# Input RMS statistics computed from the transposed input, with the load of x moved later and the first slots of the input phase rescheduled

A Trainium2 kernel in raw Bass, reviewed for correctness before it was run.

## The reference

~~~python
import jax, jax.numpy as jnp
from jax import lax
import numpy as np
D_MODEL = 2048
BATCH = 1
SEQ = 256
DEPTH = 2
CHUNK = 64
RMS_EPS = 1e-6
A_HEAD_DIM = 64
A_HEADS = (D_MODEL // 2) // A_HEAD_DIM
A_KV_HEADS = A_HEADS // 4
A_Q_PER_KV = A_HEADS // A_KV_HEADS
A_WIDTH = A_HEADS * A_HEAD_DIM
A_KV_WIDTH = A_KV_HEADS * A_HEAD_DIM
WINDOW = 128
WIN_CHUNKS = WINDOW // CHUNK
BAND = WIN_CHUNKS * CHUNK
GMLP_BLOCK = 128
B_GROUP_DIM = 128
B_GROUPS = (D_MODEL // 2) // B_GROUP_DIM
B_WIDTH = B_GROUPS * B_GROUP_DIM
HYB_IN_WIDTH = A_WIDTH + 2 * A_KV_WIDTH + 2 * B_WIDTH
HYB_MIX_WIDTH = A_WIDTH + B_WIDTH
C_HEAD_DIM = 128
C_HEADS = D_MODEL // C_HEAD_DIM
C_WIDTH = C_HEADS * C_HEAD_DIM
SB_QBLOCK = 128
FFN_HIDDEN = ((8 * D_MODEL // 3 + 255) // 256) * 256
N_EVEN = (DEPTH + 1) // 2
N_ODD = DEPTH // 2
kernel_name = "hybrid_swa_gmlp_stickbreaking_encoder"
def rms_norm(x, w):
    xf = x.astype(jnp.float32)
    y = xf * lax.rsqrt(jnp.mean(xf * xf, axis=-1, keepdims=True) + RMS_EPS)
    return (y * w.astype(jnp.float32)).astype(x.dtype)
def alibi_slopes(n_heads):
    return jnp.asarray(2.0 ** (-8.0 * np.arange(1, n_heads + 1) / n_heads), dtype=jnp.float32)
def sliding_window_sink_attention(q, k, v, q_norm_w, k_norm_w, sinks):
    b, s = q.shape[0], q.shape[1]
    nc = s // CHUNK
    qf = rms_norm(q, q_norm_w).astype(jnp.float32) * (A_HEAD_DIM ** -0.5)
    kf = rms_norm(k, k_norm_w).astype(jnp.float32)
    vf = v.astype(jnp.float32)
    qc = qf.reshape(b, nc, CHUNK, A_KV_HEADS, A_Q_PER_KV, A_HEAD_DIM)
    def band(t):
        tc = t.reshape(b, nc, CHUNK, A_KV_HEADS, A_HEAD_DIM)
        tp = jnp.pad(tc, ((0, 0), (WIN_CHUNKS - 1, 0), (0, 0), (0, 0), (0, 0)))
        return jnp.concatenate([tp[:, o:o + nc] for o in range(WIN_CHUNKS)], axis=2)
    kb, vb = band(kf), band(vf)
    logits = jnp.einsum('bnqhgd,bnkhd->bnhgqk', qc, kb)
    qi = jnp.arange(CHUNK)
    ki = jnp.arange(BAND)
    dist = jnp.abs(qi[:, None] - ki[None, :] + (WIN_CHUNKS - 1) * CHUNK).astype(jnp.float32)
    slopes = alibi_slopes(A_HEADS).reshape(A_KV_HEADS, A_Q_PER_KV, 1, 1)
    key_pos = (jnp.arange(nc)[:, None] - (WIN_CHUNKS - 1)) * CHUNK + ki[None, :]
    valid = (key_pos >= 0)[:, None, None, None, :]
    logits = jnp.where(valid, logits - slopes * dist, -jnp.inf)
    sink = sinks.astype(jnp.float32).reshape(A_KV_HEADS, A_Q_PER_KV, 1, 1)
    m = jnp.maximum(jnp.max(logits, axis=-1, keepdims=True), sink)
    p = jnp.exp(logits - m)
    probs = p / (jnp.sum(p, axis=-1, keepdims=True) + jnp.exp(sink - m))
    o = jnp.einsum('bnhgqk,bnkhd->bnqhgd', probs, vb)
    return o.reshape(b, s, A_WIDTH)
def spatial_gating(u, g, gate_norm_w, w_spatial, b_spatial):
    b, s = u.shape[0], u.shape[1]
    nb = s // GMLP_BLOCK
    u = jax.nn.gelu(u).reshape(b, nb, GMLP_BLOCK, B_GROUPS, B_GROUP_DIM)
    g = rms_norm(jax.nn.gelu(g).reshape(b, s, B_GROUPS, B_GROUP_DIM), gate_norm_w)
    g = g.reshape(b, nb, GMLP_BLOCK, B_GROUPS, B_GROUP_DIM)
    idx = jnp.arange(GMLP_BLOCK) // CHUNK
    chunk_causal = idx[None, :] <= idx[:, None]
    ws = jnp.where(chunk_causal[None], w_spatial, 0.0).astype(g.dtype)
    gate = jnp.einsum('gij,bnjgc->bnigc', ws, g) + b_spatial.T.astype(g.dtype)[:, :, None]
    return (u * gate).reshape(b, s, B_WIDTH)
def stick_breaking_attention(q, k, v):
    b, s = q.shape[0], q.shape[1]
    qf = q.astype(jnp.float32) * (C_HEAD_DIM ** -0.5)
    kf = k.astype(jnp.float32)
    vf = v.astype(jnp.float32)
    outs = []
    for i in range(s // SB_QBLOCK):
        q0, q1 = i * SB_QBLOCK, (i + 1) * SB_QBLOCK
        z = jnp.einsum('bqhd,bkhd->bhqk', qf[:, q0:q1], kf[:, :q1])
        mask = (q0 + jnp.arange(SB_QBLOCK))[:, None] > jnp.arange(q1)[None, :]
        log_beta = jax.nn.log_sigmoid(z)
        log_keep = jnp.where(mask, jax.nn.log_sigmoid(-z), 0.0)
        later = lax.cumsum(log_keep, axis=3, reverse=True) - log_keep
        w = jnp.where(mask, jnp.exp(log_beta + later), 0.0)
        outs.append(jnp.einsum('bhqk,bkhd->bqhd', w, vf[:, :q1]))
    return jnp.concatenate(outs, axis=1).reshape(b, s, C_WIDTH)
def swiglu(h, w_gate, w_up, w_down):
    return (jax.nn.silu(h @ w_gate) * (h @ w_up)) @ w_down
def setup_inputs(seed: int = 0) -> dict:
    key = jax.random.key(seed)
    ks = jax.random.split(key, 20)
    nrm = lambda k, shape, scale: jax.random.normal(k, shape, jnp.float32) * scale
    return {
        "x": nrm(ks[0], (BATCH, SEQ, D_MODEL), 1.0),
        "mixer_norm_w": 1.0 + nrm(ks[1], (DEPTH, D_MODEL), 0.02),
        "ffn_norm_w": 1.0 + nrm(ks[2], (DEPTH, D_MODEL), 0.02),
        "w_ffn_gate": nrm(ks[3], (DEPTH, D_MODEL, FFN_HIDDEN), D_MODEL ** -0.5),
        "w_ffn_up": nrm(ks[4], (DEPTH, D_MODEL, FFN_HIDDEN), D_MODEL ** -0.5),
        "w_ffn_down": nrm(ks[5], (DEPTH, FFN_HIDDEN, D_MODEL), FFN_HIDDEN ** -0.5),
        "hyb_w_in": nrm(ks[6], (N_EVEN, D_MODEL, HYB_IN_WIDTH), D_MODEL ** -0.5),
        "hyb_q_norm_w": 1.0 + nrm(ks[7], (N_EVEN, A_HEAD_DIM), 0.02),
        "hyb_k_norm_w": 1.0 + nrm(ks[8], (N_EVEN, A_HEAD_DIM), 0.02),
        "hyb_sinks": nrm(ks[9], (N_EVEN, A_HEADS), 0.5),
        "hyb_gate_norm_w": 1.0 + nrm(ks[10], (N_EVEN, B_GROUPS, B_GROUP_DIM), 0.02),
        "hyb_w_spatial": nrm(ks[11], (N_EVEN, B_GROUPS, GMLP_BLOCK, GMLP_BLOCK), GMLP_BLOCK ** -0.5),
        "hyb_b_spatial": 1.0 + nrm(ks[12], (N_EVEN, B_GROUPS, GMLP_BLOCK), 0.02),
        "hyb_w_out": nrm(ks[13], (N_EVEN, HYB_MIX_WIDTH, D_MODEL), HYB_MIX_WIDTH ** -0.5),
        "sb_w_qkv": nrm(ks[14], (N_ODD, D_MODEL, 3 * C_WIDTH), D_MODEL ** -0.5),
        "sb_w_out": nrm(ks[15], (N_ODD, C_WIDTH, D_MODEL), C_WIDTH ** -0.5),
    }
def reference(x, mixer_norm_w, ffn_norm_w, w_ffn_gate, w_ffn_up, w_ffn_down,
              hyb_w_in, hyb_q_norm_w, hyb_k_norm_w, hyb_sinks, hyb_gate_norm_w,
              hyb_w_spatial, hyb_b_spatial, hyb_w_out, sb_w_qkv, sb_w_out):
    b, s, _ = x.shape
    a_split = [A_WIDTH, A_WIDTH + A_KV_WIDTH, A_WIDTH + 2 * A_KV_WIDTH,
               A_WIDTH + 2 * A_KV_WIDTH + B_WIDTH]
    for layer in range(DEPTH):
        j = layer // 2
        h = rms_norm(x, mixer_norm_w[layer])
        if layer % 2 == 0:
            proj = h @ hyb_w_in[j]
            q, k, v, u, g = jnp.split(proj, a_split, axis=-1)
            q = q.reshape(b, s, A_HEADS, A_HEAD_DIM)
            k = k.reshape(b, s, A_KV_HEADS, A_HEAD_DIM)
            v = v.reshape(b, s, A_KV_HEADS, A_HEAD_DIM)
            attn = sliding_window_sink_attention(q, k, v, hyb_q_norm_w[j], hyb_k_norm_w[j], hyb_sinks[j])
            sgu = spatial_gating(u, g, hyb_gate_norm_w[j], hyb_w_spatial[j], hyb_b_spatial[j])
            mixed = jnp.concatenate([attn.astype(x.dtype), sgu.astype(x.dtype)], axis=-1) @ hyb_w_out[j]
        else:
            qkv = (h @ sb_w_qkv[j]).reshape(b, s, 3, C_HEADS, C_HEAD_DIM)
            o = stick_breaking_attention(qkv[:, :, 0], qkv[:, :, 1], qkv[:, :, 2])
            mixed = o.astype(x.dtype) @ sb_w_out[j]
        x = x + mixed
        h = rms_norm(x, ffn_norm_w[layer])
        x = x + swiglu(h, w_ffn_gate[layer], w_ffn_up[layer], w_ffn_down[layer])
    return x
_drawn_inputs = setup_inputs
def setup_inputs(seed=0):
    import zlib
    import numpy as np
    out = dict(_drawn_inputs(seed))
    spreads = {}
    factors = {'mixer_norm_w': 2.754,
     'ffn_norm_w': 3.141,
     'hyb_q_norm_w': 8.0,
     'hyb_k_norm_w': 8.0,
     'hyb_sinks': 7.168,
     'hyb_gate_norm_w': 7.041,
     'hyb_b_spatial': 6.128}
    for name, (base, spread) in spreads.items():
        noise = np.random.default_rng([zlib.crc32(name.encode()), seed]).standard_normal(out[name].shape)
        drawn = base * np.exp(spread * noise) if base else spread * noise
        out[name] = __import__('jax').numpy.asarray(drawn.astype(out[name].dtype))
    for name, factor in factors.items():
        out[name] = (out[name] * factor).astype(out[name].dtype)
    return out
~~~

## The kernel before

This version passed the check below.

Parts that the change does not touch are left out, as marked.

~~~python
from contextlib import ExitStack
import numpy as np
import concourse.bass as bass
import concourse.mybir as mybir
from concourse.alu_op_type import AluOpType as ALU
F32 = mybir.dt.float32
F32R = mybir.dt.float32r
ACTF = mybir.ActivationFunctionType
AX = mybir.AxisListType
P = 128
SEQ = 256
D = 2048
TT = SEQ // P
KT = D // P
CH = 512
FFN = 5632
FK = FFN // P
EPS = 1e-6
A_DIM, A_HEADS, A_KV = 64, 16, 4
A_PER = A_HEADS // A_KV
A_W, A_KVW = A_HEADS * A_DIM, A_KV * A_DIM
CHUNK = 64
B_GROUPS, B_DIM = 8, 128
B_W = B_GROUPS * B_DIM
C_DIM, C_HEADS = 128, 16
GRP = CH // P
IN_W = A_W + 2 * A_KVW + 2 * B_W
FULL = [4] * (KT // 4)
DOWN = [4] * 5 + [2, 2] + [4] * 5
PHASES = [
# ... lines 31 to 33 left out
RING = 4
class Phase:
# ... lines 36 to 51 left out
    def tiles(self, s):
        q = s % self.per_chunk
        n = self.unit_tiles[q // 2] // 2
        return sum(self.unit_tiles[: q // 2]) + (q % 2) * n, n
def make_phases():
    out, unit0, chunk0, turn0 = [], 0, 0, 0
    for n in range(len(PHASES)):
        ph = Phase(n, unit0, chunk0, turn0)
        out.append(ph)
        unit0 += ph.count * ph.units
        if ph.name not in ("out", "down"):
            chunk0 += ph.count * ph.chunks
        turn0 += ph.count * ph.turns
    return out
PH = make_phases()
BLOCKS = 2 * A_KV
BLOCK0 = 22
IN_END = PH[0].slots
def block_start(n):
    return BLOCK0 + 4 * n
IN_TURNS = sorted(
    [(12, "k"), (21, "q0"), (29, "q1"), (44, "gate0"), (48, "mix0"), (IN_END, "gate1"), (IN_END + 4, "mix1")]
    + [(block_start(n) + 4, f"p{n}") for n in range(BLOCKS)]
    + [(block_start(n) + 5, f"o{n}") for n in range(BLOCKS)]
)
IN_TURN = {name: k for k, (_, name) in enumerate(IN_TURNS)}
ROOT = {name: n for n, name in enumerate(["x", "k", "q0", "q1", "g0", "g1", "ffn0", "mix1", "ffn1"])}
SLOPES = [float(np.float32(2.0 ** (-8.0 * (h + 1) / A_HEADS))) for h in range(A_HEADS)]
def roots_per(name):
    return {"x": TT, "k": TT * A_KV, "q0": TT * 8, "q1": TT * 8, "g0": TT * GRP, "g1": TT * GRP}.get(name, TT)
def tails(n, i, first, s, ahead):
    ph, t = PH[n], s - ahead
    out = []
    if not first:
        out.append((ph, i - 1, t + ph.slots))
    elif n:
        out.append((PH[n - 1], PH[n - 1].count - 1, t + PH[n - 1].slots))
    if t >= 0:
        out.append((ph, i, t))
    return out
LOG_EXP_SET = 6
RESIDUAL = {1: (0, 1, "ffn0"), 3: (1, 2, "mix1"), 5: (2, 3, "ffn1"), 7: (3, None, None)}
def diagonal(ap):
    return ap.rearrange("p (b k) -> p b k", b=3)[:, 0:3:2, :]
def build(nc, x, xT, normw, w_gate, w_up, w_down, w_in, qkw, sinks, gnw, ws, bs, w_out0, w_qkv, w_out1,
          ident, dist, tri, strict, out):
    es = ExitStack()
    with es:
        def sem(name):
            return es.enter_context(nc.semaphore(name))
        def sb(name, shape, dt=F32, ctx=None):
            return (ctx or es).enter_context(nc.sbuf_tensor(name, shape, dt))
# ... lines 104 to 128 left out
        with ExitStack() as c0:
# ... lines 130 to 141 left out
            with ExitStack() as c1:
                xT_raw = sb("xT_raw", [P, KT, SEQ], F32, c1)
            att = sb("att", [P, 2, A_PER * SEQ], F32, c0)
            gs = sb("gs", [P, TT, CH], F32, c0)
            us = sb("us", [P, TT, CH], F32, c0)
            pT = sb("pT", [P, 2, CH], F32, c0)
        with ExitStack() as c2:
            hT_hi = sb("hT_hi", [P, FK, SEQ], F32R, c2)
            hT_lo = sb("hT_lo", [P, FK, SEQ], F32R, c2)
            hid = sb("hid", [P, TT, CH], F32, c2)
        with ExitStack() as c3:
            m1_hi = sb("m1_hi", [P, KT, SEQ], F32R, c3)
            m1_lo = sb("m1_lo", [P, KT, SEQ], F32R, c3)
            qk1 = sb("qk1", [P, TT, CH], F32, c3)
            v1 = sb("v1", [P, TT, CH], F32, c3)
            qT1 = sb("qT1", [P, GRP, SEQ], F32, c3)
            kT1 = sb("kT1", [P, GRP, SEQ], F32, c3)
            zs = sb("zs", [P, 2, 2, 3 * P], F32, c3)
            soft = sb("soft", [P, 2, 2, 3 * P], F32, c3)
            work = sb("work", [P, 2, 2, 3 * P], F32, c3)
        acc = es.enter_context(nc.psum_tensor("acc", [P, 2, TT, CH], F32))
        turn = es.enter_context(nc.psum_tensor("turn", [P, 2 * CH], F32))
        zb = es.enter_context(nc.psum_tensor("zb", [P, 2 * CH], F32))
        xt_landed = [sem(f"xt_landed{q}") for q in range(4)]
        nw_landed = sem("nw_landed")
        x_landed = sem("x_landed")
        small_landed = sem("small_landed")
        cleared = sem("cleared")
        raw_landed = [sem(f"raw_landed{q}") for q in range(RING)]
        xt_hi = sem("xt_hi")
        xt_lo = sem("xt_lo")
        hi_ready = sem("hi_ready")
        lo_ready = sem("lo_ready")
        products_done = sem("products_done")
        acc_read = sem("acc_read")
        turned = sem("turned")
        act_took = sem("act_took")
        dve_took = sem("dve_took")
        x_added = sem("x_added")
        kept = sem("kept")
        squared = sem("squared")
        root_var, root_log, root_y = sem("root_var"), sem("root_log"), sem("root_y")
        dve_chain = sem("dve_chain")
        scale_ready = sem("scale_ready")
# ... lines 186 to 196 left out
        SMALL = [(ident_sb[:], ident), (tri_sb[:], tri), (strict_sb[:], strict), (dist_sb[:], dist),
# ... lines 198 to 208 left out
        IN_COLS = [A_W, 0, CH, g_col, u_col, g_col + CH, u_col + CH]
# ... lines 210 to 223 left out
        def _(sp):
            for n, ph in enumerate(PH):
                def unit(i, u):
                    c, k = u // len(ph.unit_tiles), u % len(ph.unit_tiles)
# ... lines 228 to 233 left out
                for u in range(ph.units):
                    if n == 0 and u < 4:
                        sp.dma_start(xT_raw[:, 4 * u:4 * u + 4, :], xT[:, 4 * u:4 * u + 4, :]).then_inc(xt_landed[u], 16)
                    unit(0, u)
                if ph.count > 1:
                    with sp.Fori(1, ph.count) as i:
                        for u in range(ph.units):
                            unit(i, u)
        @block.gpsimd
        def _(pool):
            nc.gpsimd.memset(wsT[CHUNK:P, :, 0:CHUNK], 0.0).then_inc(cleared, 1)
            pool.wait_ge(cleared, 1)
            nc.gpsimd.memset(ones_sb[:], 1.0).then_inc(cleared, 1)
            pool.wait_ge(hi_ready, 5)
            for dst, src in SMALL:
                pool.dma_start(dst, src).then_inc(small_landed, 16)
            last = PH[-1]
            base = 2 * D // CH * 3
            def store(i):
                pool.wait_ge(x_added, base + 2 * i + 2)
                pool.dma_start(out.rearrange("(t p) d -> p t d", p=P)[:, :, bass.ds(i * CH, CH)],
                               x_sb[:, :, bass.ds(i * CH, CH)]).then_inc(stored, 16)
            for i in range(last.count):
                store(i)
            pool.wait_ge(stored, 16 * last.count)
        @block.scalar
        def _(act):
            loaded = [None]
            def log_and_exp():
                if loaded[0] != LOG_EXP_SET:
                    act.add_instruction(mybir.InstLoadActFuncSet(name=nc.get_next_instruction_name(), ins=[], outs=[],
                                                                 engine=mybir.EngineType.Activation, act_func_set_id=LOG_EXP_SET))
                loaded[0] = LOG_EXP_SET
            def other_table():
                loaded[0] = None
            act.dma_start(normw_sb[:], normw).then_inc(nw_landed, 16)
            def half(ph, i, s):
                if ph is PH[0] and s < 8 and s % 2 == 0:
                    q = s // 2
                    act.wait_ge(xt_landed[q], 16)
                    if q == 0:
                        act.wait_ge(nw_landed, 16)
                    for k in range(4 * q, 4 * q + 4):
                        ins = nc.scalar.activation(xT_hi[:, k, :], xT_raw[:, k, :], ACTF.Copy, scale=normw_sb[:, 0, k:k + 1])
# ... lines 278 to 280 left out
                if s % 2 == 0:
                    act.wait_ge(raw_landed[u % RING], 16 * (ph.unit0 // RING + i * (ph.units // RING) + u // RING + 1))
                if ph is not PH[0] or s >= RING:
                    act.wait_ge(products_done, 2 * (ph.half(i, s) - RING) + 2)
                k = (s % 2) * nk
                nc.scalar.activation(w_hi[:, s % RING, 0:nk, :], raw[:, u % RING, k:k + nk, :], ACTF.Copy).then_inc(hi_ready, 1)
            def take_hi(K, dst, src, scale=None):
                act.wait_ge(turned, K + 1)
                for n, (d, s) in enumerate(zip(dst, src)):
                    if scale is None:
# ... lines 291 to 294 left out
            def take_root(name):
                r, n = ROOT[name], roots_per(name)
                log_and_exp()
                act.wait_ge(root_var, r + 1)
                nc.scalar.activation(log[:, 0:n], var[:, 0:n], ACTF.Ln).then_inc(root_log, 1)
                act.wait_ge(root_log, r + 1)
                nc.scalar.activation(root[:, 0:n], log[:, 0:n], ACTF.Exp, scale=-0.5).then_inc(root_y, 1)
            def residual(ph, i, t):
                before, row, name = RESIDUAL[PH.index(ph)]
                if row is None:
                    return
                if t == ph.slots:
                    for tt in range(TT):
                        act.wait_ge(x_added, 2 * (before * (D // CH) + i) + tt + 1)
                        nc.scalar.activation(zb[:, tt * CH:(tt + 1) * CH], fresh(ph)[:, tt, :], ACTF.Square,
                                             accum_out=squares[:, tt, bass.ds(i, 1)]).then_inc(squared, 1)
                if t == ph.slots + 1:
                    take_hi(ph.turn(i), [xT_hi[:, bass.ds(i * 4 + k, 1), :] for k in range(4)],
                            [turn[:, k * SEQ:(k + 1) * SEQ] for k in range(4)],
                            [normw_sb[:, row, bass.ds(i * 4 + k, 1)] for k in range(4)])
                if t == ph.slots + 2:
                    nc.scalar.activation(x_sb[:, :, bass.ds(i * CH, CH)], fresh(ph)[:, :, :], ACTF.Copy).then_inc(kept, 1)
                    if isinstance(i, int) and i == ph.count - 1:
                        take_root(name)
            def in_work(t):
                ph = PH[0]
                if t in (3, 4):
                    if t == 3:
                        act.wait_ge(x_landed, 16)
                    else:
                        act.wait_ge(squared, 1)
                    nc.scalar.activation(qT[:, :, :].rearrange("p h t -> p (h t)"), x_sb[:, t - 3, :], ACTF.Square,
                                         accum_out=squares[:, t - 3, 0:1]).then_inc(squared, 1)
                if t == 5:
                    take_root("x")
                if t == 9:
                    act.wait_ge(acc_read, 2)
                    nc.scalar.activation(sq[:, :, 0:A_KVW], kv[:, :, 0:A_KVW], ACTF.Square).then_inc(a_squared, 1)
                    take_root("k")
                if t == 10:
                    for tt in range(TT):
                        src = kv[:, tt, A_KVW:].rearrange("p (h o d) -> p h o d", h=A_KV, o=1)
                        for o in range(2):
                            ins = nc.scalar.activation(v2[:, tt, :, o, :], src[:, :, 0, :], ACTF.Copy)
                    ins.then_inc(v_ready, 1)
                if t == 12:
                    act.wait_ge(scale_ready, 1)
                    take_hi(ph.turn(0, IN_TURN["k"]), [kT[:, 0:2, :].rearrange("p h t -> p (h t)")], [turn[:, 0:CH]], [qkw_sb[:, 1:2]])
                for b in range(2):
                    if t == 17 + 8 * b:
                        act.wait_ge(acc_read, 2 * (b + 1) + 2)
                        nc.scalar.activation(sq[:, :, :], qs[:, :, :], ACTF.Square).then_inc(a_squared, 1)
                    if t == 18 + 8 * b:
                        take_root(f"q{b}")
                    if t == 21 + 8 * b:
                        take_hi(ph.turn(0, IN_TURN[f"q{b}"]), [qT[:, 4 * b:4 * b + 2, :].rearrange("p h t -> p (h t)")],
                                [turn[:, 0:CH]], [qkw_sb[:, 2:3]])
                for b in range(2):
                    o = 16 * b
                    if t == 33 + o:
                        act.wait_ge(acc_read, 2 * (3 + 2 * b) + 2)
                        nc.scalar.activation(gs[:, :, :], gs[:, :, :], ACTF.Gelu_apprx_tanh).then_inc(g_gelu, 1)
                        other_table()
                    if t == 34 + o:
                        act.wait_ge(g_gelu, b + 1)
                        nc.scalar.activation(sq[:, :, :], gs[:, :, :], ACTF.Square).then_inc(a_squared, 1)
                    if t == 35 + o:
                        take_root(f"g{b}")
                    if t == 41 + o:
                        act.wait_ge(acc_read, 2 * (4 + 2 * b) + 2)
                        nc.scalar.activation(us[:, :, :], us[:, :, :], ACTF.Gelu_apprx_tanh).then_inc(u_gelu, 1)
                        other_table()
                    if t == (44, 58)[b]:
                        K = ph.turn(0, IN_TURN[f"gate{b}"])
                        act.wait_ge(turned, K + 1)
                        for g in range(GRP):
                            ins = nc.scalar.activation(sq[:, 1, g * P:(g + 1) * P], turn[:, CH + g * P:CH + (g + 1) * P],
# ... lines 372 to 376 left out
                for n in range(BLOCKS):
                    s, g, T = block_start(n), n // 2, n % 2
                    W = P * (T + 1)
                    if t == s + 2:
                        log_and_exp()
                        act.wait_ge(top_ready, n + 1)
                        for j in range(A_PER):
                            a = att[:, n % 2, j * W:(j + 1) * W]
                            nc.scalar.activation(a, a, ACTF.Exp, bias=neg_top[:, j:j + 1], accum_out=sums[:, j:j + 1])
                        nc.scalar.activation(sink_e[:, :], sink_e[:, :], ACTF.Exp).then_inc(exp_done, 1)
                    if t == s + 4:
                        w = CH if T else CH // 2
# ... lines 389 to 394 left out
            def up_work(ph, i, t):
                if t == 9:
                    act.wait_ge(acc_read, 2 * ph.chunk(i, 0) + 2)
                    nc.scalar.activation(hid[:, :, :], hid[:, :, :], ACTF.Silu).then_inc(silu_done, 1)
                    other_table()
                if t == ph.slots + 1:
                    take_hi(ph.turn(i), [hT_hi[:, bass.ds(4 * i, 4), :]], [turn[:, :].rearrange("p (k t) -> p k t", k=4)])
            def qkv_work(ph, g, t):
# ... lines 403 to 407 left out
                for p in range(2):
                    n = 2 * g + p
                    if t == 18 + p:
                        act.wait_ge(z_done, n + 1)
                        nc.scalar.activation(zs[:, p], zv, ACTF.Copy).then_inc(z_copied, 1)
                    if t == 19 + 2 * p:
                        act.wait_ge(z_copied, n + 1)
                        nc.scalar.activation(work[:, p], zs[:, p], ACTF.Abs).then_inc(z_abs, 1)
                    if t == 20 + p:
                        act.wait_ge(z_abs, n + 1)
                        nc.scalar.activation(work[:, p], work[:, p], ACTF.Exp, scale=-1.0).then_inc(z_exp, 1)
                    if t == 20 + 2 * p:
                        act.wait_ge(z_exp, n + 1)
                        nc.scalar.activation(work[:, p], work[:, p], ACTF.Ln, bias=1.0).then_inc(z_log, 1)
                    if t == 23 + 2 * p:
                        act.wait_ge(diff_ready, n + 1)
                        nc.scalar.activation(work[:, p], work[:, p], ACTF.Exp).then_inc(w_exp, 1)
                    if t == 25 + 2 * p:
                        take_hi(ph.turn(g, 2 + p), [m1_hi[:, bass.ds(4 * g + 2 * p, 2), :]],
                                [turn[:, 0:CH].rearrange("p (h t) -> p h t", h=2)])
            def between(ph, i, t):
                if ph.name == "in":
                    in_work(t)
                elif ph.name == "up":
                    up_work(ph, i, t)
                elif ph.name == "qkv":
                    qkv_work(ph, i, t)
                else:
                    residual(ph, i, t)
            for n, ph in enumerate(PH):
                def iteration(i, first):
                    for s in range(ph.slots):
                        half(ph, i, s)
                        if n == 0 and s == 2:
                            act.dma_start(x_sb[:], x.rearrange("(t p) d -> p t d", p=P)).then_inc(x_landed, 16)
                        for work_of in tails(n, i, first, s, 2):
                            between(*work_of)
                iteration(0, True)
                if ph.count > 1:
                    with act.Fori(1, ph.count) as i:
                        iteration(i, False)
        @block.vector
        def _(dve):
            links = [0]
            def link(ins):
                links[0] += 1
                ins.then_inc(dve_chain, 1)
                dve.wait_ge(dve_chain, links[0])
            def half(ph, i, s):
                if ph is PH[0] and s < 8 and s % 2 == 0:
                    q = s // 2
                    dve.wait_ge(xt_hi, q + 1)
                    for k in range(4 * q, 4 * q + 4):
                        ins = nc.vector.scalar_tensor_tensor(out=xT_lo[:, k, :], in0=xT_raw[:, k, :], scalar=normw_sb[:, 0, k:k + 1],
                                                             in1=f32(xT_hi[:, k, :]), op0=ALU.mult, op1=ALU.subtract)
                    ins.then_inc(xt_lo, 1)
                _, nk = ph.tiles(s)
                k = (s % 2) * nk
                dve.wait_ge(hi_ready, ph.half(i, s) + 1)
                nc.vector.tensor_tensor(w_lo[:, s % RING, 0:nk, :], raw[:, (s // 2) % RING, k:k + nk, :],
                                        f32(w_hi[:, s % RING, 0:nk, :]), ALU.subtract).then_inc(lo_ready, 1)
            def evacuate(ph, i, c, dst, const=None):
                for tt in range(TT):
# ... lines 471 to 476 left out
                    ins.then_inc(acc_read, 1)
            def give_var(name, sums_in, width):
                n = roots_per(name)
                if sums_in is not None:
# ... lines 481 to 484 left out
                    link(nc.vector.tensor_reduce(dst, sums_in, AX.X, ALU.add))
                nc.vector.tensor_scalar(var[:, 0:n], var[:, 0:n], 1.0 / width, EPS, ALU.mult, ALU.add).then_inc(root_var, 1)
            def refine(name, dst=None):
                n = roots_per(name)
# ... lines 489 to 502 left out
            def take(K, dst, src, scale=None):
# ... lines 504 to 506 left out
                else:
                    nc.vector.tensor_scalar(dst, src, scale, None, ALU.mult).then_inc(dve_took, 1)
            def leave(ph, i, c):
                if ph.name == "in":
# ... lines 511 to 513 left out
                elif ph.name == "qkv":
                    if c == 0:
                        evacuate(ph, i, c, qk1, C_DIM ** -0.5)
                    else:
                        evacuate(ph, i, c, (qk1, v1)[c - 1])
                elif ph.name == "up":
                    if c == 0:
                        evacuate(ph, i, c, hid)
                        return
                    dve.wait_ge(silu_done, ph.layer * ph.count + i + 1)
                    for tt in range(TT):
                        dve.wait_ge(products_done, 2 * ph.last_half(i, 1) + tt + 1)
                        nc.vector.scalar_tensor_tensor(out=hid[:, tt, :], in0=acc[:, 1, tt, :], scalar=rstd[:, tt:tt + 1],
                                                       in1=hid[:, tt, :], op0=ALU.mult, op1=ALU.mult).then_inc(acc_read, 1)
                else:
                    before, row, _ = RESIDUAL[PH.index(ph)]
                    if before and row is None:
                        dve.wait_ge(kept, 4 * before)
                    elif before:
                        dve.wait_ge(kept, 4 * before + i)
                    elif not (isinstance(i, int) and i == 0):
                        dve.wait_ge(kept, i)
                    for tt in range(TT):
                        dve.wait_ge(products_done, 2 * ph.last_half(i, 0) + tt + 1)
                        xs = x_sb[:, tt, bass.ds(i * CH, CH)]
                        dst = xs if row is None else fresh(ph)[:, tt, :]
                        nc.vector.tensor_tensor(dst, acc[:, 0, tt, :], xs, ALU.add).then_inc(x_added, 1)
            def residual(ph, i, t):
                before, row, name = RESIDUAL[PH.index(ph)]
                if row is None:
                    return
                if t == ph.slots + 1:
                    take_lo(ph.turn(i), [xT_lo[:, bass.ds(i * 4 + k, 1), :] for k in range(4)],
                            [turn[:, k * SEQ:(k + 1) * SEQ] for k in range(4)],
                            [xT_hi[:, bass.ds(i * 4 + k, 1), :] for k in range(4)],
                            [normw_sb[:, row, bass.ds(i * 4 + k, 1)] for k in range(4)])
                if isinstance(i, int) and i == ph.count - 1:
                    if t == ph.slots + 2:
                        dve.wait_ge(squared, TT + 2 * (before + 1) * (D // CH))
                        give_var(name, squares[:, :, :], D)
                    if t == ph.slots + 3:
                        refine(name, rstd[:, :])
            def in_work(t):
                ph = PH[0]
                if t == 5:
                    dve.wait_ge(squared, TT)
                    give_var("x", squares[:, :, 0:1], D)
                if t == 6:
                    refine("x", rstd[:, :])
                if t == 7:
                    dve.wait_ge(small_landed, 16 * len(SMALL))
                    nc.vector.tensor_scalar(qkw_sb[:, 2:3], qkw_sb[:, 0:1], A_DIM ** -0.5, None, ALU.mult).then_inc(scale_ready, 1)
                if t == 9:
                    dve.wait_ge(a_squared, 1)
                    give_var("k", sq[:, :, 0:A_KVW].rearrange("p t (h d) -> p t h d", h=A_KV), A_DIM)
                if t == 10:
                    refine("k")
                if t == 11:
                    for tt in range(TT):
                        for o in range(2):
                            ins = nc.vector.tensor_tensor(
                                k2[:, tt, :, o, :], kv[:, tt, 0:A_KVW].rearrange("p (h d) -> p h d", h=A_KV),
                                root[:, tt * A_KV:(tt + 1) * A_KV].unsqueeze(2).to_broadcast([P, A_KV, A_DIM]), ALU.mult)
                    ins.then_inc(k_ready, 1)
                if t == 12:
                    take(ph.turn(0, IN_TURN["k"]), kT[:, 2:4, :].rearrange("p h t -> p (h t)"), turn[:, CH:2 * CH], qkw_sb[:, 1:2])
                for b in range(2):
                    o = 8 * b
                    if t == 18 + o:
                        dve.wait_ge(a_squared, 2 + b)
                        give_var(f"q{b}", sq[:, :, :].rearrange("p t (h d) -> p (t h) d", d=A_DIM), A_DIM)
                    if t == 19 + o:
                        refine(f"q{b}")
                    if t == 20 + o:
                        q = qs[:, :, :].rearrange("p t (h d) -> p (t h) d", d=A_DIM)
                        nc.vector.tensor_tensor(q, q, root[:, 0:16].unsqueeze(2).to_broadcast([P, 16, A_DIM]),
                                                ALU.mult).then_inc(q_ready, 1)
                    if t == 21 + o:
                        take(ph.turn(0, IN_TURN[f"q{b}"]), qT[:, 4 * b + 2:4 * b + 4, :].rearrange("p h t -> p (h t)"),
                             turn[:, CH:2 * CH], qkw_sb[:, 2:3])
                for b in range(2):
                    o = 16 * b
                    if t == 35 + o:
                        dve.wait_ge(a_squared, 4 + b)
                        give_var(f"g{b}", sq[:, :, :].rearrange("p t (h d) -> p (t h) d", d=B_DIM), B_DIM)
                    if t == 36 + o:
                        refine(f"g{b}")
# ... lines 601 to 618 left out
                    if t == (45, 59)[b]:
                        dve.wait_ge(act_took, ph.turn(0, IN_TURN[f"gate{b}"]) + 1)
                        nc.vector.tensor_tensor(us[:, 1, :], us[:, 1, :], sq[:, 1, :], ALU.mult).then_inc(mix_ready, 1)
                    if t == (48, 60)[b]:
                        k = 8 + 4 * b
                        take_lo(ph.turn(0, IN_TURN[f"mix{b}"]), [m0_lo[:, k:k + 4, :].rearrange("p k t -> p (k t)")],
                                [turn[:, :]], [m0_hi[:, k:k + 4, :].rearrange("p k t -> p (k t)")])
                for n in range(BLOCKS):
                    s, g, T = block_start(n), n // 2, n % 2
                    W = P * (T + 1)
# ... lines 629 to 637 left out
                    if t == s + 1:
# ... lines 639 to 642 left out
                        nc.vector.tensor_tensor(sink_e[:, :], sk, top[:, :], ALU.subtract)
                        nc.vector.tensor_scalar(neg_top[:, :], top[:, :], -1.0, None, ALU.mult).then_inc(top_ready, 1)
                    if t == s + 3:
                        dve.wait_ge(exp_done, n + 1)
                        link(nc.vector.tensor_tensor(sums[:, :], sums[:, :], sink_e[:, :], ALU.add))
                        link(nc.vector.reciprocal(inv[:, :], sums[:, :]))
                        nc.vector.tensor_tensor(a, a, inv[:, :].unsqueeze(2).to_broadcast([P, A_PER, W]), ALU.mult).then_inc(p_ready, 1)
                    if t == s + 4:
                        if T:
# ... lines 652 to 663 left out
            def qkv_work(ph, g, t):
# ... lines 665 to 669 left out
                for p in range(2):
                    n = 2 * g + p
                    if t == 21 + 2 * p:
                        dve.wait_ge(z_log, n + 1)
                        nc.vector.scalar_tensor_tensor(out=soft[:, p], in0=zs[:, p], scalar=0.0, in1=work[:, p],
                                                       op0=ALU.max, op1=ALU.add).then_inc(soft_made, 1)
                        dve.wait_ge(soft_made, n + 1)
                        for h in range(2):
# ... lines 678 to 683 left out
                    if t == 24 + 2 * p:
                        dve.wait_ge(w_exp, n + 1)
                        for h in range(2):
                            d = diagonal(work[:, p, h])
                            ins = nc.vector.scalar_tensor_tensor(out=d, in0=d, scalar=1.0,
                                                                 in1=strict_sb[:, :].unsqueeze(1).to_broadcast([P, 2, P]),
                                                                 op0=ALU.min, op1=ALU.mult)
                        ins.then_inc(w_ready, 1)
                    if t == 25 + 2 * p:
                        at = (slice(None), bass.ds(4 * g + 2 * p, 2), slice(None))
                        take_lo(ph.turn(g, 2 + p), [m1_lo[at]], [turn[:, 0:CH].rearrange("p (h t) -> p h t", h=2)], [m1_hi[at]])
            def between(ph, i, t):
                if ph.name == "in":
                    in_work(t)
                elif ph.name == "up":
                    up_work(ph, i, t)
                elif ph.name == "qkv":
                    qkv_work(ph, i, t)
                else:
                    residual(ph, i, t)
            for n, ph in enumerate(PH):
                def iteration(i, first):
                    for s in range(ph.slots):
                        for w, j, t in tails(n, i, first, s, 2):
                            if t and t % w.per_chunk == 0 and t <= w.slots:
                                leave(w, j, t // w.per_chunk - 1)
                        half(ph, i, s)
                        for work_of in tails(n, i, first, s, 2):
                            between(*work_of)
                iteration(0, True)
                if ph.count > 1:
                    with dve.Fori(1, ph.count) as i:
                        iteration(i, False)
            leave(PH[-1], PH[-1].count - 1, 0)
        @block.tensor
        def _(pe):
            def stationary_ready(n, s):
                ph = PH[n]
                if n == 0:
                    pe.wait_ge(xt_lo, s // 2 + 1)
                    return
                prev = PH[n - 1]
                k0, nk = ph.tiles(s)
                if n == 1:
                    K = prev.turn(0, IN_TURN[f"o{2 * s + 1}" if s < 4 else f"mix{(s - 4) // 2}"])
                elif n == 5:
                    K = prev.turn(s // 2, 2 + s % 2)
                else:
                    K = prev.turn((k0 + nk - 1) // 4)
                pe.wait_ge(dve_took, K + 1)
            def accumulator_free(n, i, c, tt, first):
# ... lines 735 to 738 left out
                elif ph.name in ("out", "down"):
                    if first:
                        i0, c0 = {1: (0, 6), 3: (PH[2].count - 1, 0), 5: (PH[4].count - 1, 2), 7: (PH[6].count - 1, 0)}[n]
                        pe.wait_ge(acc_read, 2 * PH[n - 1].chunk(i0, c0) + tt + 1)
                    else:
                        pe.wait_ge(x_added, 2 * (RESIDUAL[n][0] * (D // CH) + i - 1) + tt + 1)
# ... lines 745 to 748 left out
                elif not first:
                    pe.wait_ge(acc_read, 2 * ph.chunk(i - 1, 2 if ph.chunks == 3 and c == 0 else c) + tt + 1)
            def half(n, i, s, first):
                ph = PH[n]
# ... lines 753 to 758 left out
                for tt in range(TT):
# ... lines 760 to 762 left out
                    for k in range(nk):
# ... lines 764 to 766 left out
                        nc.tensor.matmul(dst, h, wl, start=False, stop=False)
                        ins = nc.tensor.matmul(dst, l, wh, start=False, stop=q == ph.per_chunk - 1 and k == nk - 1)
                    ins.then_inc(products_done, 1)
            def turn_free(K):
                if isinstance(K, int) and K == 0:
                    return
                pe.wait_ge(act_took, K)
                pe.wait_ge(dve_took, K)
            def turn_tiles(K, tiles):
                turn_free(K)
                for at, src in tiles:
                    ins = nc.tensor.transpose(turn[:, at:at + P], src, ident_sb[:, :])
                ins.then_inc(turned, 1)
            def turn_chunk(K, src):
                turn_tiles(K, [(k * SEQ + tt * P, src[:, tt, k * P:(k + 1) * P]) for k in range(4) for tt in range(TT)])
            def residual(ph, i, t):
                before, row, _ = RESIDUAL[PH.index(ph)]
                if row is not None and t == ph.slots + 1:
                    pe.wait_ge(x_added, 2 * (before * (D // CH) + i) + 2)
                    turn_chunk(ph.turn(i), fresh(ph))
            def in_work(t):
                ph = PH[0]
                if t == 12:
                    pe.wait_ge(small_landed, 16 * len(SMALL))
                    pe.wait_ge(cleared, 2)
                    pe.wait_ge(k_ready, 1)
                    turn_tiles(ph.turn(0, IN_TURN["k"]),
                               [(h * SEQ + tt * P, k2[:, tt, h].rearrange("p o d -> p (o d)")) for h in range(A_KV) for tt in range(TT)])
                for b in range(2):
                    if t == 21 + 8 * b:
                        pe.wait_ge(q_ready, b + 1)
                        turn_chunk(ph.turn(0, IN_TURN[f"q{b}"]), qs)
                    if t == (44, 56)[b]:
                        pe.wait_ge(g_ready, b + 1)
                        turn_free(ph.turn(0, IN_TURN[f"gate{b}"]))
                        for tt in range(TT):
                            for g in range(GRP):
                                ins = nc.tensor.matmul(turn[:, tt * CH + g * P:tt * CH + (g + 1) * P], wsT[:, GRP * b + g, :],
                                                       gs[:, tt, g * P:(g + 1) * P], start=True, stop=True)
                        ins.then_inc(turned, 1)
# ... lines 807 to 809 left out
                for n in range(BLOCKS):
                    s, g, T = block_start(n), n // 2, n % 2
                    W = P * (T + 1)
                    if t == s:
                        K = ph.turn(0, IN_TURN["q0" if g < 2 else "q1"]) + 1
# ... lines 815 to 915 left out
def kernel(x, mixer_norm_w, ffn_norm_w, w_ffn_gate, w_ffn_up, w_ffn_down, hyb_w_in, hyb_q_norm_w, hyb_k_norm_w,
# ... lines 917 to 940 left out
    aps = {n: nc.dram_tensor(f"in_{n}", a.shape, mybir.dt.from_np(a.dtype), kind="ExternalInput").ap() for n, a in arrays.items()}
    out = nc.dram_tensor("out_0", (SEQ, D), F32, kind="ExternalOutput").ap()
# ... lines 943 to 946 left out
~~~

## The change

The sum of squares for the first RMS norm no longer needs the row-major x. ScalarE squares the four landed quarters of `xT_raw` into the idle `kv`, `k2`, `v2` and `kT` buffers, VectorE adds them, and TensorE contracts the partitions against a ones column into `zb`. The x load can then move from slot 2 to slot 16, which leaves early DMA bandwidth to the weights. The small loads, the root of x, the first evacuation and the k work move later to match, and the first residual add takes over the wait for x.

~~~diff
--- before.py
+++ after.py
@@ -69,9 +69,9 @@
 IN_END = PH[0].slots
 def block_start(n):
     return BLOCK0 + 4 * n
 IN_TURNS = sorted(
-    [(12, "k"), (21, "q0"), (29, "q1"), (44, "gate0"), (48, "mix0"), (IN_END, "gate1"), (IN_END + 4, "mix1")]
+    [(13, "k"), (21, "q0"), (29, "q1"), (44, "gate0"), (48, "mix0"), (IN_END, "gate1"), (IN_END + 4, "mix1")]
     + [(block_start(n) + 4, f"p{n}") for n in range(BLOCKS)]
     + [(block_start(n) + 5, f"o{n}") for n in range(BLOCKS)]
 )
 IN_TURN = {name: k for k, (_, name) in enumerate(IN_TURNS)}
@@ -161,11 +161,14 @@
             work = sb("work", [P, 2, 2, 3 * P], F32, c3)
         acc = es.enter_context(nc.psum_tensor("acc", [P, 2, TT, CH], F32))
         turn = es.enter_context(nc.psum_tensor("turn", [P, 2 * CH], F32))
         zb = es.enter_context(nc.psum_tensor("zb", [P, 2 * CH], F32))
+        xt_squares = [kv[:, :, :].rearrange("p a b -> p (a b)"), k2[:, :, :, :, :].rearrange("p a b c d -> p (a b c d)"),
+                      v2[:, :, :, :, :].rearrange("p a b c d -> p (a b c d)"), kT[:, :, :].rearrange("p a b -> p (a b)")]
         xt_landed = [sem(f"xt_landed{q}") for q in range(4)]
         nw_landed = sem("nw_landed")
         x_landed = sem("x_landed")
+        xt_squared, xt_summed, xt_ssq = sem("xt_squared"), sem("xt_summed"), sem("xt_ssq")
         small_landed = sem("small_landed")
         cleared = sem("cleared")
         raw_landed = [sem(f"raw_landed{q}") for q in range(RING)]
         xt_hi = sem("xt_hi")
@@ -243,9 +246,9 @@
         def _(pool):
             nc.gpsimd.memset(wsT[CHUNK:P, :, 0:CHUNK], 0.0).then_inc(cleared, 1)
             pool.wait_ge(cleared, 1)
             nc.gpsimd.memset(ones_sb[:], 1.0).then_inc(cleared, 1)
-            pool.wait_ge(hi_ready, 5)
+            pool.wait_ge(hi_ready, 9)
             for dst, src in SMALL:
                 pool.dma_start(dst, src).then_inc(small_landed, 16)
             last = PH[-1]
             base = 2 * D // CH * 3
@@ -317,28 +320,24 @@
                     if isinstance(i, int) and i == ph.count - 1:
                         take_root(name)
             def in_work(t):
                 ph = PH[0]
-                if t in (3, 4):
-                    if t == 3:
-                        act.wait_ge(x_landed, 16)
-                    else:
-                        act.wait_ge(squared, 1)
-                    nc.scalar.activation(qT[:, :, :].rearrange("p h t -> p (h t)"), x_sb[:, t - 3, :], ACTF.Square,
-                                         accum_out=squares[:, t - 3, 0:1]).then_inc(squared, 1)
-                if t == 5:
+                if 1 <= t <= 4:
+                    nc.scalar.activation(xt_squares[t - 1], xT_raw[:, 4 * t - 4:4 * t, :].rearrange("p k t -> p (k t)"),
+                                         ACTF.Square).then_inc(xt_squared, 1)
+                if t == 7:
                     take_root("x")
-                if t == 9:
+                if t == 10:
                     act.wait_ge(acc_read, 2)
                     nc.scalar.activation(sq[:, :, 0:A_KVW], kv[:, :, 0:A_KVW], ACTF.Square).then_inc(a_squared, 1)
                     take_root("k")
-                if t == 10:
+                if t == 11:
                     for tt in range(TT):
                         src = kv[:, tt, A_KVW:].rearrange("p (h o d) -> p h o d", h=A_KV, o=1)
                         for o in range(2):
                             ins = nc.scalar.activation(v2[:, tt, :, o, :], src[:, :, 0, :], ACTF.Copy)
                     ins.then_inc(v_ready, 1)
-                if t == 12:
+                if t == 13:
                     act.wait_ge(scale_ready, 1)
                     take_hi(ph.turn(0, IN_TURN["k"]), [kT[:, 0:2, :].rearrange("p h t -> p (h t)")], [turn[:, 0:CH]], [qkw_sb[:, 1:2]])
                 for b in range(2):
                     if t == 17 + 8 * b:
@@ -437,9 +436,9 @@
             for n, ph in enumerate(PH):
                 def iteration(i, first):
                     for s in range(ph.slots):
                         half(ph, i, s)
-                        if n == 0 and s == 2:
+                        if n == 0 and s == 16:
                             act.dma_start(x_sb[:], x.rearrange("(t p) d -> p t d", p=P)).then_inc(x_landed, 16)
                         for work_of in tails(n, i, first, s, 2):
                             between(*work_of)
                 iteration(0, True)
@@ -532,8 +531,10 @@
                     elif before:
                         dve.wait_ge(kept, 4 * before + i)
                     elif not (isinstance(i, int) and i == 0):
                         dve.wait_ge(kept, i)
+                    if not before and isinstance(i, int) and i == 0:
+                        dve.wait_ge(x_landed, 16)
                     for tt in range(TT):
                         dve.wait_ge(products_done, 2 * ph.last_half(i, 0) + tt + 1)
                         xs = x_sb[:, tt, bass.ds(i * CH, CH)]
                         dst = xs if row is None else fresh(ph)[:, tt, :]
@@ -548,35 +549,44 @@
                             [xT_hi[:, bass.ds(i * 4 + k, 1), :] for k in range(4)],
                             [normw_sb[:, row, bass.ds(i * 4 + k, 1)] for k in range(4)])
                 if isinstance(i, int) and i == ph.count - 1:
                     if t == ph.slots + 2:
-                        dve.wait_ge(squared, TT + 2 * (before + 1) * (D // CH))
+                        dve.wait_ge(squared, 2 * (before + 1) * (D // CH))
                         give_var(name, squares[:, :, :], D)
                     if t == ph.slots + 3:
                         refine(name, rstd[:, :])
             def in_work(t):
                 ph = PH[0]
                 if t == 5:
-                    dve.wait_ge(squared, TT)
-                    give_var("x", squares[:, :, 0:1], D)
-                if t == 6:
+                    dve.wait_ge(xt_squared, 4)
+                    for d, o in ((0, 1), (2, 3), (0, 2)):
+                        ins = nc.vector.tensor_tensor(xt_squares[d], xt_squares[d], xt_squares[o], ALU.add)
+                        if o == 2:
+                            ins.then_inc(xt_summed, 1)
+                        else:
+                            link(ins)
+                if t == 7:
+                    dve.wait_ge(xt_ssq, 1)
+                    nc.vector.tensor_scalar(var[:, 0:TT], zb[:, :].rearrange("p (b c) -> p b c", b=TT)[:, :, 0], 1.0 / D, EPS,
+                                            ALU.mult, ALU.add).then_inc(root_var, 1)
+                if t == 8:
                     refine("x", rstd[:, :])
-                if t == 7:
+                if t == 9:
                     dve.wait_ge(small_landed, 16 * len(SMALL))
                     nc.vector.tensor_scalar(qkw_sb[:, 2:3], qkw_sb[:, 0:1], A_DIM ** -0.5, None, ALU.mult).then_inc(scale_ready, 1)
-                if t == 9:
+                if t == 10:
                     dve.wait_ge(a_squared, 1)
                     give_var("k", sq[:, :, 0:A_KVW].rearrange("p t (h d) -> p t h d", h=A_KV), A_DIM)
-                if t == 10:
+                if t == 11:
                     refine("k")
-                if t == 11:
+                if t == 12:
                     for tt in range(TT):
                         for o in range(2):
                             ins = nc.vector.tensor_tensor(
                                 k2[:, tt, :, o, :], kv[:, tt, 0:A_KVW].rearrange("p (h d) -> p h d", h=A_KV),
                                 root[:, tt * A_KV:(tt + 1) * A_KV].unsqueeze(2).to_broadcast([P, A_KV, A_DIM]), ALU.mult)
                     ins.then_inc(k_ready, 1)
-                if t == 12:
+                if t == 13:
                     take(ph.turn(0, IN_TURN["k"]), kT[:, 2:4, :].rearrange("p h t -> p (h t)"), turn[:, CH:2 * CH], qkw_sb[:, 1:2])
                 for b in range(2):
                     o = 8 * b
                     if t == 18 + o:
@@ -704,9 +714,11 @@
             for n, ph in enumerate(PH):
                 def iteration(i, first):
                     for s in range(ph.slots):
                         for w, j, t in tails(n, i, first, s, 2):
-                            if t and t % w.per_chunk == 0 and t <= w.slots:
+                            if w is PH[0] and t == 9:
+                                leave(w, j, 0)
+                            elif t and t % w.per_chunk == 0 and t <= w.slots and not (w is PH[0] and t == 8):
                                 leave(w, j, t // w.per_chunk - 1)
                         half(ph, i, s)
                         for work_of in tails(n, i, first, s, 2):
                             between(*work_of)
@@ -785,11 +797,19 @@
                     pe.wait_ge(x_added, 2 * (before * (D // CH) + i) + 2)
                     turn_chunk(ph.turn(i), fresh(ph))
             def in_work(t):
                 ph = PH[0]
-                if t == 12:
+                if t == 7:
+                    pe.wait_ge(xt_summed, 1)
+                    pe.wait_ge(cleared, 2)
+                    for tt in range(TT):
+                        for k in range(4):
+                            at = k * SEQ + tt * P
+                            ins = nc.tensor.matmul(zb[:, tt * CH:tt * CH + 1], xt_squares[0][:, at:at + P], ones_sb[:, 0:1],
+                                                   start=k == 0, stop=k == 3)
+                    ins.then_inc(xt_ssq, 1)
+                if t == 13:
                     pe.wait_ge(small_landed, 16 * len(SMALL))
-                    pe.wait_ge(cleared, 2)
                     pe.wait_ge(k_ready, 1)
                     turn_tiles(ph.turn(0, IN_TURN["k"]),
                                [(h * SEQ + tt * P, k2[:, tt, h].rearrange("p o d -> p (o d)")) for h in range(A_KV) for tt in range(TT)])
                 for b in range(2):
~~~

## The check

The check is the build for the chip, then a run in the instruction-level simulator with its race detector on. The run must end, and the outputs must be finite and agree with the reference within bounds. The ways it can end:

A. it passes
B. a data race: two accesses to the same memory (SBUF, PSUM or DRAM) that nothing orders, a PSUM bank conflict among them
C. a semaphore race: a wait that different increments can meet, or an increment or clear that is not ordered with a wait and can change what the wait sees
D. deadlock or hang: instructions wait on each other for ever, whether the build finds the cycle, the simulator stops, or the run times out
E. NaN or inf turns up in an output or on the way
F. wrong values: finite, but they differ from the reference by more than the check allows
G. a read of memory that was never written or still holds another tile's data, or an access out of bounds
H. the build refuses the kernel: no space, an operand or instruction that the hardware rules do not allow, or a check of the builder such as low-precision accumulation
I. the chip stops the program with an error

## The review, before the run

**Squares of xT.** ACT squares quarter `t - 1` at t = 1..4, which is s = 3..6. It has already waited on `xt_landed[q]` at s = 0, 2, 4, 6, and `half` runs before `between`, so t = 4 at s = 6 is covered. All four scratch views hold 1024 floats: 2·512, 2·4·2·64 twice, and 4·256. `xT_raw` is later overlaid by `att`, `gs` and `us`. DVE waits `xt_squared` 4 long before it writes those. Safe.

**Adds.** The pairs (0,1) and (2,3) are linked, and (0,2) raises `xt_summed`. Only the third pair has `o == 2`. Safe.

**Matmul into zb.** PE waits `xt_summed` and `cleared` 2. Column `k*SEQ + tt*P` matches the flattened (k, token) layout, so output partition p of tile tt is token `tt*P + p`. The two groups lie in separate banks, each with its own `start`. DVE reads only columns 0 and 512, after `xt_ssq`. `ones_sb` is taken to be 128 partitions of fp32; its declaration is not shown.

**Reuse of the scratch.**
- `kv` is overwritten by `leave` at t = 9, after DVE waited on `xt_ssq` at t = 7.
- `v2` is overwritten by ACT at t = 11, after `take_root("x")` waited on `root_var`.
- `k2` and `kT` are rewritten at t = 12 and 13, behind the same chain.
- `zb` is next written at block 0 (t = 22), after the q0 turn that DVE took.

**Deadlock.** ACT, DVE and PE meet at t = 7, as they already meet at the k turn. At s = 9 ACT and DVE finish `half(9)` before blocking, so PE gets its operands. DVE refines x at t = 8 and `leave` of chunk 0 is moved to t = 9, so `rstd` is ready. `hi_ready` 9 for the small loads depends on nothing downstream.

**Counts.** `squared` loses the two increments from x. The wait becomes 8, 16, 24 for the three residuals, matching two increments per chunk over four chunks. `root_var` still rises once per root.

**x_sb, the least trustworthy place.** The DMA now issues at `if n == 0 and s == 16`. ACT's old `act.wait_ge(x_landed, 16)` is gone. It used to order x before `squared`, and so before DVE. The replacement in `leave` is `if not before and isinstance(i, int) and i == 0: dve.wait_ge(x_landed, 16)`.

The question is when `leave` runs for PH[1], chunk 0. The out phase has 8 slots and `per_chunk` 8; `stationary_ready` for n = 1 indexes s < 4 as o-blocks and 4..7 as mix0 and mix1. In `iteration(0, True)` the tail time is t = s − 2, at most 5, so t = 8 is never reached there.

Chunk 0 leaves at s = 2 of the next iteration, through `out.append((ph, i - 1, t + ph.slots))`. That iteration is the body of `dve.Fori(1, ph.count)`, where `i` is a loop register expression. `i - 1` is zero at run time but is not a Python `int`, so the condition is false when the code is built. The last chunk arrives from PH[2]'s first iteration as integer 3, which fails `i == 0`.

The wait is therefore never emitted. The neighbouring `kept` wait survives the same pattern because its condition is negated: the symbolic case emits a wait for a value that is 0 on the first trip.

No other wait on `x_landed` is visible. Nothing orders the DMA's write of `x_sb` before DVE's `tensor_tensor(dst, acc[:, 0, tt, :], xs, ALU.add)`. The Trainium skill's DMA page says the data is known to have landed only when the full completion increment has been waited on. The load has about 40 slots to land, so values would probably be right and the read initialised. The missing edge is what a race detector reports.

**Numerics.** The same fp32 sum in another order. Safe.

Chances: A 0.09, B 0.80, C 0.01, D 0.03, E 0.01, F 0.01, G 0.02, H 0.03, I 0.00.

Forecast: B

## The result

The version failed with a data race.

~~~text
RaceCondition: Single-core race (core 0)
READ(x_sb) without proper synchronization with prior op WRITE(x_sb) that updates x_landed to 16, but this READ only waited on x_landed >= 0. The prior op is SDMA packets on HWDGE queue of Activation (qActDynamicHW) engines 0,1,2,3,4,5,6,7,8,9,10,11,12,13,14,15 (#1 on engine 0).
Prior Instruction I-1093 : ACT DMACopy out=[dt.float32@x_sb_set:[[4096, 128], [2048, 2], [1, 2048]]] in=[dt.float32@in_x_set:[[2048, 128], [262144, 2], [1, 2048]]] queue=qActDynamicHW mode=Copy oob_is_err=True cce_op=AluOpType.bypass single_packet=False ant_dge_precooked=True  update:S[x_landed]+=16
Current Instruction I-3769 : DVE TensorTensor out=[dt.float32@kv_set:[[1024, 128], [1, 512]]] in=[dt.float32@acc_set:[[2048, 128], [1, 512]], dt.float32@x_sb_set:R[DVE_tmp_3774][[4096, 128], [1, 512]]] op=AluOpType.add  update:S[x_added]++1
~~~

## The repair

A later version passed the same check. Against the failing version:

~~~diff
--- before.py
+++ after.py
@@ -318,18 +318,21 @@
                 if t == ph.slots + 2:
                     nc.scalar.activation(x_sb[:, :, bass.ds(i * CH, CH)], fresh(ph)[:, :, :], ACTF.Copy).then_inc(kept, 1)
                     if isinstance(i, int) and i == ph.count - 1:
                         take_root(name)
             def in_work(t):
                 ph = PH[0]
                 if 1 <= t <= 4:
                     nc.scalar.activation(xt_squares[t - 1], xT_raw[:, 4 * t - 4:4 * t, :].rearrange("p k t -> p (k t)"),
                                          ACTF.Square).then_inc(xt_squared, 1)
+                if t == IN_END:
+                    act.wait_ge(x_landed, 16)
+                    act.sem_inc(kept, 1)
                 if t == 7:
                     take_root("x")
                 if t == 10:
                     act.wait_ge(acc_read, 2)
                     nc.scalar.activation(sq[:, :, 0:A_KVW], kv[:, :, 0:A_KVW], ACTF.Square).then_inc(a_squared, 1)
                     take_root("k")
                 if t == 11:
                     for tt in range(TT):
                         src = kv[:, tt, A_KVW:].rearrange("p (h o d) -> p h o d", h=A_KV, o=1)
@@ -520,26 +523,19 @@
                         evacuate(ph, i, c, hid)
                         return
                     dve.wait_ge(silu_done, ph.layer * ph.count + i + 1)
                     for tt in range(TT):
                         dve.wait_ge(products_done, 2 * ph.last_half(i, 1) + tt + 1)
                         nc.vector.scalar_tensor_tensor(out=hid[:, tt, :], in0=acc[:, 1, tt, :], scalar=rstd[:, tt:tt + 1],
                                                        in1=hid[:, tt, :], op0=ALU.mult, op1=ALU.mult).then_inc(acc_read, 1)
                 else:
                     before, row, _ = RESIDUAL[PH.index(ph)]
-                    if before and row is None:
-                        dve.wait_ge(kept, 4 * before)
-                    elif before:
-                        dve.wait_ge(kept, 4 * before + i)
-                    elif not (isinstance(i, int) and i == 0):
-                        dve.wait_ge(kept, i)
-                    if not before and isinstance(i, int) and i == 0:
-                        dve.wait_ge(x_landed, 16)
+                    dve.wait_ge(kept, 1 + (D // CH) * before + (0 if row is None else i))
                     for tt in range(TT):
                         dve.wait_ge(products_done, 2 * ph.last_half(i, 0) + tt + 1)
                         xs = x_sb[:, tt, bass.ds(i * CH, CH)]
                         dst = xs if row is None else fresh(ph)[:, tt, :]
                         nc.vector.tensor_tensor(dst, acc[:, 0, tt, :], xs, ALU.add).then_inc(x_added, 1)
             def residual(ph, i, t):
                 before, row, name = RESIDUAL[PH.index(ph)]
                 if row is None:
                     return
~~~

## Which parts matter

Each of these was run through the same check:

- only the part of the repair at lines 327 to 327 (from `if t == 7:`) of the failing version: passed the check
- only the part of the repair at lines 529 to 536 (from `if before and row is None:`) of the failing version: deadlocked ("DeadlockException: Deadlock detected! / simulate(): machine quiescent with 17 timeline(s) still parked — deadlock: /   core 0 I-1000: parked on SemWait { wait: SyncWait { sync_type: semaphore, id: 124, ant_name: Some("x_added"), wait_mode: sem_ge_imm, wait_value: Some(26), wait_reg: None }, receive_overhead_ns: 8 }")

## Why

**The fault.** The change moved the load of `x_sb` to `if n == 0 and s == 16` and removed ACT's `act.wait_ge(x_landed, 16)`. That wait had ordered the load before `squared`, and DVE waited on `squared`. The replacement on DVE is guarded by `if not before and isinstance(i, int) and i == 0:`. That guard is evaluated while the kernel is built, and it is never true for the call it was meant for.

The first residual add belongs to chunk 0 of `PH[1]`, which has 8 slots. In `iteration(0, True)` the tail time is `s - 2`, at most 5, so `leave` is not reached for `PH[1]` there.

Chunk 0 leaves at s = 2 of the next iteration, through `out.append((ph, i - 1, t + ph.slots))` with t + slots = 8. That body is traced once inside `dve.Fori(1, ph.count)`, so `i - 1` is a register expression. Its value is 0 on the first trip, but it is not a Python `int`. The last chunk arrives from `PH[2]` as the integer 3 and fails `i == 0`. The wait is therefore emitted nowhere.

The message agrees. The reader is a DVE `TensorTensor` add whose `x_sb_set` operand is addressed by `R[DVE_tmp_3774]`, which is the loop form. It had waited only on `x_landed >= 0`. The prior write is the ACT-issued DMA that updates `x_landed` by 16.

The negated guard next to it, `elif not (isinstance(i, int) and i == 0): dve.wait_ge(kept, i)`, does emit a wait in the loop. Its value is 0 on the first trip, so it orders nothing against the load.

**The repair.** The hunk at line 327 passes alone, so it holds the cure. At `t == IN_END` (s = 2 of `PH[1]`'s first iteration) ACT waits for all 16 of `x_landed`. Every later `hi_ready` increment by ACT then follows the load. DVE's `half` waits on those increments for s = 3 to 7 of that iteration, and for s = 0 and 1 of the next, before it reaches the add. This is a real order, not a way of silencing the check.

In that run DVE's `kept` waits are unchanged, so the first is still for 0. That means `act.sem_inc(kept, 1)` cannot be what orders the add there. The wait on ACT without the increment is the smallest repair the evidence supports (not run).

The hunk at lines 529 to 536 has two uses. It raises every `kept` wait by one, which matches the extra increment, and it deletes the dead guard. With the first hunk alone those waits are one looser than before. That run still passed, and the `hi_ready` chain appears to order the copies too.

**The second hunk alone deadlocks.** No extra increment exists there.
- On DVE, `kept >= 1` now stands before the first add, and that add raises `x_added`.
- On ACT, the wait on `x_added` at `t == ph.slots` stands before the copy at `t == ph.slots + 2`, and that copy raises `kept`.

DVE waits for ACT's copy, and ACT waits for DVE's add. The printed wait for 26 is GpSimd's first store: `base` is 24, plus 2. It is one of the 17 parked timelines and not the cause.

**Not settled.** The runs do not show whether the output values of the failing version were right.

## On a chip

It could do harm: DVE may add an `x_sb` slice that has not landed, because the Trainium skill's DMA page says only the full count of 16 means all the data is there. The load has 50 slots in which to arrive (40 of the input phase, 8 of the out phase and 2 of the next trip), so an early read may be rare. This rests on that page and on the slot count in the code; no chip run is shown.

## The review in hindsight

The review was right. The deciding step was to ask when the guarded `leave` is traced: "`i - 1` is zero at run time but is not a Python `int`, so the condition is false when the code is built." It also closed both other routes, the first iteration (t at most 5) and the last chunk (integer 3). It checked that the neighbouring `kept` wait, with its negated condition, gives a wait for 0 on the first trip.

One number is off. "The load has about 40 slots to land" counts only what remains of the input phase after slot 16. The add comes after 8 more slots of the out phase and 2 of the next trip, which makes 50. The forecast does not depend on it.

## What to carry to other kernels

When a wait moves under a test such as `isinstance(i, int) and i == 0`, list every call that reaches it and check whether that index is a Python integer or a loop register when the code is traced. In a software-pipelined loop the tail of trip 0 can be emitted inside the loop body, where such a test is false. When a removed wait was the only one on a DMA's semaphore, find the emitted wait that replaces it. When all waits on a counter are raised by one, check that the matching increment exists, since the raised waits alone deadlocked here.
